# A change to a kernel

A Trainium2 kernel in Tile. Each change is traced through the code before it is run; then its result is given, and at the end why.

## The inputs

From the reference program:

~~~python
D_MODEL = 1024
BATCH = 1
SEQ = 256
DEPTH = 1
DN_HEADS = 8
DN_HEAD_DIM = 128
DN_CONV = 4
DN_CHUNK = 64
NSA_HEADS = 8
NSA_KV_HEADS = 2
NSA_HEAD_DIM = 128
NSA_CMP_LEN = 32
NSA_CMP_STRIDE = 16
NSA_CMP_HIDDEN = 256
NSA_SEL_LEN = 64
NSA_SEL_TOPK = 16
NSA_SEL_QBLOCK = 64
NSA_WINDOW = 512
NSA_WIN_QBLOCK = 128
ROPE_THETA = 500000.0
ROPE_DIM = NSA_HEAD_DIM // 4
D_FF = 2816
FFN_CONV = 3
LN_EPS = 1e-5
RMS_EPS = 1e-6
DEEPNORM_ALPHA = (2.0 * DEPTH) ** 0.25
DEEPNORM_BETA = (8.0 * DEPTH) ** -0.25
DN_WIDTH = DN_HEADS * DN_HEAD_DIM
NSA_WIDTH = NSA_HEADS * NSA_HEAD_DIM
NSA_KV_WIDTH = NSA_KV_HEADS * NSA_HEAD_DIM
IN_SIZES = (DN_WIDTH, DN_WIDTH, DN_WIDTH, DN_WIDTH, DN_HEADS, DN_HEADS,
            NSA_WIDTH, NSA_KV_WIDTH, NSA_KV_WIDTH, NSA_KV_WIDTH, NSA_KV_WIDTH,
            NSA_KV_WIDTH, NSA_KV_WIDTH, 3 * NSA_HEADS, D_MODEL, D_MODEL)
D_IN = sum(IN_SIZES)
kernel_name = "hybrid_gdn_nsa_convglu_deepnorm"
~~~

The reference program's inputs, by name, type and shape:

~~~text
x: float32 [1, 256, 1024]
w_in: float32 [1, 1024, 8744]
dn_conv_w: float32 [1, 4, 3072]
dn_a_log: float32 [1, 8]
dn_dt_bias: float32 [1, 8]
dn_norm_w: float32 [1, 128]
cmp_pos_k: float32 [1, 32, 128]
cmp_pos_v: float32 [1, 32, 128]
cmp_k_w1: float32 [1, 4096, 256]
cmp_k_w2: float32 [1, 256, 128]
cmp_v_w1: float32 [1, 4096, 256]
cmp_v_w2: float32 [1, 256, 128]
w_branch_dn: float32 [1, 1024, 1024]
w_branch_nsa: float32 [1, 1024, 1024]
w_out: float32 [1, 1024, 1024]
ln1_g: float32 [1, 1024]
ln1_b: float32 [1, 1024]
ffn_w_up: float32 [1, 1024, 5632]
ffn_conv_w: float32 [1, 3, 5632]
ffn_conv_b: float32 [1, 5632]
ffn_w_down: float32 [1, 2816, 1024]
ln2_g: float32 [1, 1024]
ln2_b: float32 [1, 1024]
~~~

## The kernel

This version passes the check below. Parts that the changes do not touch are left out, as marked.

~~~python
import math
import concourse.bass as bass
import concourse.tile as tile
from concourse import mybir
F32 = mybir.dt.float32
F32R = mybir.dt.float32r
BF = mybir.dt.bfloat16
AF = mybir.ActivationFunctionType
OP = mybir.AluOpType
AX = mybir.AxisListType
S = 256
D = 1024
H = 8
DH = 128
FF = 2816
NFF = FF // 128
NCMP = 15
LN_EPS = 1e-5
RMS_EPS = 1e-6
ALPHA = 2.0 ** 0.25
SCALE = DH ** -0.5
NEG = -1.0e30
OFF = dict(q=0, k=1024, v=2048, z=3072, b=4096, a=4104, nq=4112, kc=5136, vc=5392, ksl=5648,
           vsl=5904, kwn=6160, vwn=6416, ng=6672, mgd=6696, mgn=7720)
CP = {}
PP = {}
def _slots(table, *items):
    o = 0
    for name, n in items:
        table[name] = (o, n)
        o += n
    return o
N_CP = _slots(CP, ("ident", 128), ("tri", 128), ("blk", 128), ("d0", 128), ("d1", 128), ("strip", 63), ("pick", 16),
              ("mL", 64), ("mQ", 64), ("l16", 64), ("l32", 64), ("bm", 4), ("caus", 128), ("cmask", 30), ("sel", 30), ("ccos", 15), ("csin", 15))
N_PP = _slots(PP, ("cw", 96), ("alog", 4), ("dtb", 4), ("nw", 1), ("pe", 64), ("fcw", 132),
              ("fcb", 44), ("g1", 8), ("b1", 8), ("w2", 512))
N_PA = 169
N_CA = CP["mL"][0]
def head_plan():
    seq = [(n, i) for n in ("k", "q") for i in range(8)] + [(n, i) for n in ("kc", "vc") for i in range(2)]
    body = [("nq", i) for i in range(8)] + [("ksl", 0), ("ksl", 1), ("kwn", 0), ("kwn", 1)]
    body += [("vt", i) for i in range(4)]
    for i, b in enumerate(body):
        seq += [b, ("cmp", i)]
    return seq
HEAD = head_plan()
def plan():
    seq = list(HEAD)
    for n in ("v", "z", "mgd", "mgn", "wd", "wn"):
        seq += [(n, i) for i in range(8)]
    seq += [("wo", i) for i in range(8)]
    for j in range(NFF):
        seq += [("ug", j), ("uv", j)]
        if 0 < j < NFF - 4:
            seq.append(("dn", j - 1))
    seq += [("dn", NFF - 5), ("dn", NFF - 4), ("dn", NFF - 3), ("dn", NFF - 2), ("dn", NFF - 1)]
    return seq
PLAN = plan()
CMP = [i for i, b in enumerate(PLAN) if b[0] == "cmp"]
GEMM = [i for i, b in enumerate(PLAN) if b[0] != "cmp"]
W = dict(p40=1, pgm=2, later=2, rows=1, mask=5, expL=0, expQ=0, vs=2, inv=2, step=1, back=5, lev=1, la=1,
         lb=1, sa=2, sb=1, sc=1, ra=4, rb=3, rc=0, rd=0, lw=0, tw=0, rw=0, ca=2, cb=1, smalls=1, w40=2, t40=1, s1=0, s2=1, wa=1, wb=1,
         wc=0, sv=0, wv=0, lc=0, s3=1, s4=1, ss=0, z=0, on=0, oc=1, sim=1, vb=1, rest=0, zz=1)
WAITS = dict(back0=4, ca0=2, ca1=0, cb0=2, cb1=5, expL0=0, expQ0=0, la0=2, la2=1, la3=3, later0=0, later1=1,
             later3=2, lb0=1, lb1=2, lb2=2, lb3=0, lc0=0, lc1=0, lev0=3, mask0=5, oc0=2, oc1=1, oc2=0, oc3=0,
             on0=0, p400=2, pgm0=3, rb0=4, rest0=2, rows0=1, s10=0, s30=1, s32=1, s34=0, s36=8, s37=0, s41=2,
             s42=3, s43=2, sa2=2, sc0=1, sc2=1, sc3=1, sim0=2, sim2=0, sim3=0, ss0=2, step2=0, sv0=0, t400=1,
             vb0=3, w400=2, wa0=1, wa1=3, wa3=2, wa5=3, wa7=2, wb0=0, wb2=2, wc0=0, wc1=2, wc4=0, wc5=0, wc6=0,
             wv0=4, wv1=0, z0=1, zz0=1)
PUMPS = {}
WO_T = 3
POOL, POOL_END = 768, 20
LAST = 6
EARLY = 4
WARM = 8
BUDGET = 100
CMP_LEAD = 6
class Body:
    def wait(self, name, cost=0):
        self.cost += cost
        n = self.seen.get(name, 0)
        self.seen[name] = n + 1
        for _ in range(WAITS.get(f"{name}{n}", W[name])):
            yield
    def __init__(self, tc, A, out):
        self.tc, self.nc, self.A, self.out = tc, tc.nc, A, out
        self.gens, self.heavy, self.flags, self.cost = [], [], set(), 0
    def pump(self):
        self.cost, held = 0, []
        for g in list(self.gens):
            if g in self.heavy and self.cost >= BUDGET:
                held.append(g)
                continue
            try:
                next(g)
            except StopIteration:
                self.gens.remove(g)
        self.gens = held + [g for g in self.gens if g not in held]
    def drain(self, flag):
        while flag not in self.flags:
            assert self.gens, flag
            self.pump()
    def start(self, g, heavy=False):
        self.gens.append(g)
        if heavy:
            self.heavy.append(g)
    SETS = {AF.Exp: "natural_log_exp_and_others", AF.Ln: "natural_log_exp_and_others", AF.Silu: "silu_and_others",
            AF.Sigmoid: "sigmoid_and_others"}
    table = None
    def tab(self, func):
        t = self.SETS.get(func)
        if t and t != self.table:
            self.nc.scalar.preload_act_table_set(t)
            self.table = t
    def act(self, out, in_, func, **kw):
        self.tab(func)
        self.nc.scalar.activation(out, in_, func, **kw)
    def ps(self, name="ps"):
        return self.psum.tile([128, 512], F32, name=name, tag="s", bufs=4)
    def scr(self, name="scr"):
        return self.work.tile([128, 512], F32, name=name, tag="scr", bufs=3)
    def ps_g(self):
        return self.psum.tile([128, 256], F32, name="pg", tag="g", bufs=2)
    def cp(self, name):
        o, n = CP[name]
        return self.cpk[:, o:o + n]
    def pp(self, name):
        o, n = PP[name]
        return self.ppk[:, o:o + n]
    def small(self, n, name):
        return self.consts.tile([128, n], F32, name=name)
    def dma_chunk(self, n):
        t = self.ring.tile([128, 1024], F32, name="raw", bufs=6)
        self.nc.sync.dma_start(t, self.A["w"][GEMM[n]])
        self.raw[n] = t
    def cmp_slot(self, n):
        return self.AT[:, 1024 * (n % 4):1024 * (n % 4) + 1024]
    def split_chunk(self, i):
# ... lines 139 to 146 left out
        else:
            hi, lo = (self.ring.tile([128, 1024], F32R, name=n, bufs=3) for n in ("hi", "lo"))
            self.split_open += 1
        n = 256 if i == 2 else 1024
        for o in range(0, 1024, n):
            nc.scalar.copy(hi[:, o:o + n], raw[:, o:o + n])
            if i == 2:
                nc.vector.tensor_tensor(lo[:, o:o + n], raw[:, o:o + n], hi[:, o:o + n].bitcast(F32), op=OP.subtract)
        n = POOL if 2 < i < POOL_END else 512 if i >= len(GEMM) - LAST else 1024
        if i != 2:
            nc.vector.tensor_tensor(lo[:, :n], raw[:, :n], hi[:, :n].bitcast(F32), op=OP.subtract)
# ... lines 158 to 161 left out
    def gemm_index(kind, idx):
        return GEMM.index(PLAN.index((kind, idx)))
    def set_alt(self, kind, idx, mem):
        self.alt[self.gemm_index(kind, idx)] = [mem[:, o:o + 1024] for o in (0, 1024)]
    def next_chunk(self, kind, idx):
        i = self.cur
        assert PLAN[GEMM[i]] == (kind, idx), (PLAN[GEMM[i]], kind, idx)
        self.cur += 1
        return self.sp.pop(i)
    def done_chunk(self, kind, idx):
        i = self.gemm_index(kind, idx)
        if i in self.plain:
            del self.plain[i]
        elif i not in self.alt:
            self.split_open -= 1
    def ahead(self, limit=3, most=99):
        while most and self.n_split in self.raw and (self.split_open < limit or self.n_split in self.alt or self.n_split in self.plain):
            self.split_chunk(self.n_split)
            self.n_split += 1
            most -= 1
            self.feed()
        self.feed()
    def defer(self, fn):
        def g():
            yield
            fn()
        self.start(g())
    def feed(self):
        held = lambda: [*self.raw, *(i for i, h in self.plain.items() if h)]
        while self.n_dma < len(GEMM) and self.n_dma - min(held(), default=self.n_dma) < 6:
            self.dma_chunk(self.n_dma)
            self.n_dma += 1
        if self.n_split >= CMP_LEAD and self.n_cmp < 16:
            while self.n_cmp < min(16, self.cmp_done + 4):
                self.nc.sync.dma_start(self.cmp_slot(self.n_cmp), self.A["w"][CMP[self.n_cmp]])
                self.n_cmp += 1
    def setup(self):
        nc, tc = self.nc, self.tc
        A = self.A
# ... lines 201 to 209 left out
        self.X = f.tile([128, 2, 8, 256], F32R, name="X")
        self.Y = f.tile([128, 2, 8, 256], F32R, name="Y")
        self.QK = f.tile([128, 2, 4, 8, 64], F32, name="QK", tag="qk", bufs=1)
        self.WS = f.tile([128, 2048], F32R, name="WS", tag="v", bufs=1)[:, :640].rearrange("p (w k n) -> p w k n", w=2, k=8)
        self.LT = f.tile([128, 4096], F32, name="LT")
        lt = lambda n: self.LT[:, 1024 * n:1024 * n + 1024].rearrange("p (u j) -> p u j", u=16)
        self.L, self.T, self.TT, self.QKT = lt(0), lt(1), lt(2), lt(3)
        self.Z = f.tile([128, 8, 256], F32, name="Z")
        self.KD = f.tile([128, 16, 128], F32, name="KD")
        self.AT = f.tile([128, 4608], F32, name="AT")
        self.NQ = f.tile([128, 8, 256], F32, name="NQ")
        self.KC = f.tile([128, 2, 2, 256], F32, name="KC")
        self.KCC = f.tile([128, 2, NCMP], F32, name="KCC")
        self.VCC = f.tile([NCMP, 2, 128], F32, name="VCC")
        self.VT = f.tile([128, 2, 512], F32, name="VT")
        self.misc = f.tile([128, 2048], F32, name="misc")
        self.ST = f.tile([128, 8, 128], F32, name="ST")
        self.VN = f.tile([128, 2, 4, 128], F32, name="VN")
        self.cpk = c.tile([128, N_CP], F32, name="cpk")
        self.ppk = c.tile([128, N_PP], F32, name="ppk")
        self.first = self.AT[:, :4096].rearrange("p (k c) -> p k c", k=8)
        self.xT = self.first[:, :, :256]
        ws = self.KD.rearrange("p u j -> p (u j)")[:, :320].rearrange("p (k n) -> p k n", k=8)
        self.tab(AF.Silu)
        self.idb = c.tile([128, 128], BF, name="idb")
        self.causb = c.tile([128, 128], BF, name="causb")
# ... lines 236 to 261 left out
    def mm_feat(self, hi, lo, src, half=None):
        nc = self.nc
        pg = self.ps("pg")[:, :256] if self.cur < EARLY else self.ps_g()
        hi = hi.rearrange("p (k m) -> p k m", k=8)
        lo = lo.rearrange("p (k m) -> p k m", k=8)
        for k in range(8):
            nc.tensor.matmul(pg, hi[:, k], src[:, 0, k], start=(k == 0), stop=False)
            nc.tensor.matmul(pg, hi[:, k], src[:, 1, k], start=False, stop=False)
            nc.tensor.matmul(pg, lo[:, k], src[:, 0, k], start=False, stop=(k == 7))
        return pg
    def first_pair(self, kind, evac):
        pgs = [self.ps("pg")[:, :256] for _ in range(2)]
        for k in range(8):
            for n, pg in enumerate(pgs):
                self.nc.tensor.matmul(pg, self.first[:, k, 256 + 128 * n:384 + 128 * n], self.xT[:, k],
                                      start=(k == 0), stop=(k == 7))
        for n, pg in enumerate(pgs):
            evac(pg, n)
            self.ahead(2 + n)
            self.pump()
    def feat(self, kind, idx, src, evac):
        pg = self.mm_feat(*self.next_chunk(kind, idx), src)
        self.done_chunk(kind, idx)
        evac(pg, idx)
        self.ahead()
        for _ in range(PUMPS.get((kind, idx), 1)):
            self.pump()
    def conv(self, pg, dst, cw, b=None):
        nc = self.nc
        n = cw.shape[-1]
        if b is None:
            self.act(dst, pg, AF.Copy, scale=cw[:, n - 1:n])
        else:
            self.act(dst, pg, AF.Identity, scale=cw[:, n - 1:n], bias=b)
        for s in range(1, n):
            nc.vector.scalar_tensor_tensor(dst[:, s:], pg[:, :S - s], cw[:, n - 1 - s:n - s], dst[:, s:],
                                           op0=OP.mult, op1=OP.add)
    def smalls(self):
        nc = self.nc
        ws = self.KD.rearrange("p u j -> p (u j)")[:, :320].rearrange("p (k n) -> p k n", k=8)
        wh, wl = self.WS[:, 0], self.WS[:, 1]
        nc.scalar.copy(wh, ws)
        nc.vector.tensor_tensor(wl, ws, wh.bitcast(F32), op=OP.subtract)
        s40 = self.KD.rearrange("p u j -> p (u j)")[0:40, 512:768]
        yield from self.wait("w40")
        p = self.ps("p40")[0:40, 0:256]
# ... lines 308 to 327 left out
        for e in range(2):
            rows = slice(64 * e, 64 * e + 64)
            src = lambda o: pd[rows, :, :, o + e:o + 8:2].rearrange("p c t a -> p t c a")
            dst = lambda o: ab[rows, o:o + 16].rearrange("p (t c a) -> p t c a", t=2, c=2)
            nc.vector.tensor_scalar(dst(0), src(0), -1.0, None, op0=OP.mult)
            nc.vector.tensor_tensor(dst(16), src(8), self.pp("dtb")[rows, None, None, :].to_broadcast([64, 2, 2, 4]),
                                    op=OP.add)
        nc.vector.tensor_scalar(nb, ab, -1.0, None, op0=OP.mult)
# ... lines 336 to 345 left out
        la = self.small(4, "la")
        self.act(e, nb, AF.Exp, scale=-1.0)
        self.act(ea, self.pp("alog"), AF.Exp)
        self.act(self.gate, sm[:, :, 16:40], AF.Exp, scale=-1.0)
        nc.vector.tensor_scalar(u, e, 1.0, None, op0=OP.add)
        self.act(la, ea, AF.Ln)
# ... lines 352 to 370 left out
        nc.gpsimd.tensor_tensor(g.rearrange("p (c a) -> p c a", a=4), sp[:, 16:32].rearrange("p (c a) -> p c a", a=4),
                                ea[:, None, :].to_broadcast([128, 4, 4]), op=OP.mult)
        yield from self.wait("pgm")
        pgm = self.ps("pgm")
        nc.tensor.matmul(pgm[:, 0:16], self.cp("tri"), g, start=True, stop=True)
        nc.tensor.matmul(pgm[:, 16:32], self.cp("blk"), g, start=True, stop=True)
        for e_ in range(2):
            nc.tensor.matmul(pgm[:, 32 + 16 * e_:48 + 16 * e_],
                             self.cp("blk")[:, 64 * e_:64 * e_ + 1].to_broadcast([128, 128]), g,
                             start=True, stop=True)
        self.G = self.small(32, "G")
# ... lines 382 to 386 left out
        self.flags.add("smalls")
    def norm_sq(self, w, h):
        nc = self.nc
        def slot(h):
            i = (8 * w + h) % 6
            return self.AT[:, 4096 + 256 * (i - 4):4352 + 256 * (i - 4)] if i > 3 else \
                self.VN.rearrange("p w a v -> p (w a v)")[:, 256 * i:256 * i + 256]
        s = self.QK[:, w, :, h]
        nc.gpsimd.tensor_tensor(slot(h).rearrange("p (c t) -> p c t", c=4), s, s, op=OP.mult)
        def later():
            yield from self.wait("later")
            r = 2 * w + h // 4
            for j in range(4):
                nc.tensor.matmul(self.pss[32 * j:32 * j + 32], self.cp("strip")[:, 31 - r:63 - r], slot(h - 3 + j),
                                 start=(r == 0), stop=(r == 3), skip_group_check=True)
            self.n_ss += 1
        if h % 4 == 3:
            self.start(later())
    def delta(self):
        nc = self.nc
        while self.n_ss < 4 or "smalls" not in self.flags:
            yield
        QK, V, KD, L, T, TT, QKT = self.QK, self.V, self.KD, self.L, self.T, self.TT, self.QKT
        G, GL = self.G[:, 0:16], self.G[:, 16:32]
        ssb = self.VN.rearrange("p w a v -> p (w a v)")[:, 0:256]
        nc.scalar.copy(ssb, self.pss)
        yield from self.wait("ss")
        pss = self.ps("pss")[:, :32].rearrange("p (c w a) -> p c w a", c=4, w=2)
        for c in range(4):
            for e in range(2):
                nc.tensor.matmul(pss[64 * e:64 * e + 64, c].rearrange("p w a -> p (w a)"), ssb[:, 64 * c:64 * c + 64],
                                 self.cp("pick")[:, 8 * e:8 * e + 8], start=True, stop=True)
        lnr = self.small(32, "lnr")
        self.act(lnr.rearrange("p (w c a) -> p c w a", w=2, c=4), pss, AF.Ln, bias=self.eps6)
        nc.vector.tensor_scalar(lnr, lnr, -0.5, None, op0=OP.mult)
        rc = self.small(32, "rcat")
        self.nEK, self.EQ = self.small(16, "nEK"), self.small(16, "EQ")
        Rk, Rq, bL = rc[:, 0:16], rc[:, 16:32], self.small(16, "bL")
        nc.vector.tensor_tensor(Rk, lnr[:, 0:16], G, op=OP.subtract)
        nc.vector.scalar_tensor_tensor(Rq, G, math.log(SCALE), lnr[:, 16:32], op0=OP.add, op1=OP.add)
        nc.vector.tensor_tensor(bL, G, self.lnb, op=OP.add)
        nc.vector.tensor_tensor(bL, bL, lnr[:, 0:16], op=OP.add)
        self.act(self.nEK, bL, AF.Exp)
        self.act(self.EQ, Rq, AF.Exp)
        self.act(self.egl, self.egl, AF.Exp)
        nc.vector.tensor_scalar(self.nEK, self.nEK, -1.0, None, op0=OP.mult)
        ce = self.small(32, "ce")
        nc.vector.tensor_tensor(ce[:, 0:16], Rk, GL, op=OP.add)
        nc.vector.tensor_copy(ce[:, 16:32], self.lnb)
        self.act(ce, ce, AF.Exp)
        yield from self.wait("rows")
        pr = self.ps("pr")
        nc.tensor.transpose(pr[0:32, 0:128], rc, self.cp("ident"))
        rrow = self.consts.tile([32, 128], F32, name="rrow")
        nc.vector.tensor_copy(rrow, pr[0:32, 0:128])
        scr = self.dram.tile([2, 2, 16, 64], F32, name="rscr")
        lq = self.LT.rearrange("p (w n) -> p w n", w=4)[:, 0:4:3]
        for w in range(2):
            nc.gpsimd.dma_start(scr[w].rearrange("e u t -> u e t"),
                                rrow[16 * w:16 * w + 16].rearrange("u (e t) -> u e t", e=2))
        yield from self.wait("rw")
        for e in range(2):
            nc.gpsimd.dma_start(lq[64 * e:64 * e + 64], bass.AP(tensor=scr.tensor, offset=scr.offset + 1024 * e,
                                                                ap=[[0, 64], [2048, 2], [1, 1024]]))
        yield from self.wait("mask")
        bc = lambda t, n, m: t[:, :, None].to_broadcast([128, n, m])
        for eng, dst, m, b in ((nc.vector, L, "mL", bL), (nc.gpsimd, QKT, "mQ", Rk)):
            for hf in range(2):
                us = slice(8 * hf, 8 * hf + 8)
                eng.tensor_tensor(dst[:, us], dst[:, us], self.cp(m)[:, None, :].to_broadcast([128, 8, 64]),
                                  op=OP.add)
                eng.tensor_tensor(dst[:, us], dst[:, us], bc(b[:, us], 8, 64), op=OP.add)
        yield from self.wait("expL")
        self.act(L, L, AF.Exp)
        yield from self.wait("expQ")
        self.act(QKT, QKT, AF.Exp)
        for c in range(4):
            us = slice(4 * c, 4 * c + 4)
            tok = slice(64 * c, 64 * c + 64)
            s = self.ps("psim").rearrange("p (u w j) -> p u w j", u=4, w=2)
            for h in range(8):
                nc.tensor.matmul(s[64 * (h % 2):64 * (h % 2) + 64, h // 2], QK[:, 0, c, h], QK[:, :, c, h],
                                 start=True, stop=True)
            pk = self.ps("pk").rearrange("p (u j) -> p u j", u=4)
            for a in range(4):
                nc.tensor.transpose(pk[:, a], QK[:, 0, c, 2 * a:2 * a + 2].rearrange("p h t -> p (h t)"), self.cp("ident"))
            lq = self.LT.rearrange("p (w u j) -> p u w j", w=4, u=16)[:, us, 0:4:3]
            nc.vector.tensor_tensor(lq, s, lq, op=OP.mult)
            nc.vector.tensor_tensor(KD[:, us], pk, bc(ce[:, us], 4, 128), op=OP.mult)
            yield from self.wait("sim", 11)
        def v_side():
            while "v" not in self.flags:
                yield
            yield from self.wait("vs")
            for c0 in (0, 2):
                pvs = []
                for c in (c0, c0 + 1):
                    pv = self.ps("pv").rearrange("p (u j) -> p u j", u=4)
                    pvs.append(pv)
                    for a in range(4):
                        nc.tensor.transpose(pv[:, a], self.VB[:, 4 * c + a], self.cp("ident"))
                for c, pv in zip((c0, c0 + 1), pvs):
                    us = slice(4 * c, 4 * c + 4)
                    nc.vector.tensor_tensor(self.VB[:, us], pv, bc(ce[:, 16 + 4 * c:20 + 4 * c], 4, 128), op=OP.mult)
                yield from self.wait("vb", 7)
            self.flags.add("vb")
# ... lines 493 to 503 left out
        sl = self.dram.tile([16, 128, 16], F32, name="lscr")
        nc.gpsimd.dma_start(sl.rearrange("u p j -> p u j"), Lc)
        yield from self.wait("lw")
        nc.gpsimd.dma_start(vf[:, 256:512], sl.rearrange("u (b i) j -> (u b) (i j)", b=8))
        tmp = self.scr("itmp")
        nc.vector.memset(Xi[:, 0], 0.0)
        nc.vector.memset(vf[:, 512:768:17], 1.0)
        yield from self.wait("inv")
        for j in range(15):
            n, m = 15 - j, j + 1
            t = tmp[:, :n * m].rearrange("p (r c) -> p r c", r=n)
            nc.gpsimd.tensor_tensor(t, Ln[:, j + 1:16, j:j + 1].to_broadcast([128, n, m]),
                                    Xi[:, 0, j:j + 1, 0:m].to_broadcast([128, n, m]), op=OP.mult)
            nc.gpsimd.tensor_tensor(Xi[:, 0, j + 1:16, 0:m], Xi[:, 0, j + 1:16, 0:m], t, op=OP.subtract)
            if j % 3 == 2:
                yield from self.wait("step")
        nc.gpsimd.tensor_copy(Xi[:, 1], Xi[:, 0].rearrange("p r c -> p c r"))
        st = self.dram.tile([2, 16, 128, 16], F32, name="tscr")
# ... lines 522 to 526 left out
        yield from self.wait("back")
        tp = self.LT[:, 1024:3072].rearrange("p (n j) -> p n j", j=64)
        tc = vf[:, 0:512].rearrange("p (n j) -> p n j", j=16)
        for b, eng in enumerate((nc.vector, nc.gpsimd, nc.vector, None)):
            o = tp[:, :, 16 * b:16 * b + 16]
            if eng:
                eng.tensor_scalar(o, tc, bm[:, b:b + 1], None, op0=OP.mult)
            else:
                self.act(o, tc, AF.Copy, scale=bm[:, b:b + 1])
        yield from self.wait("lev")
        def tiles(us):
            for i, u in enumerate(us):
                for e in range(2):
                    yield i, u, slice(64 * e, 64 * e + 64)
        def level(hf, lvl, last):
            us = range(8 * hf, 8 * hf + 8)
            sl = slice(8 * hf, 8 * hf + 8)
            pa = self.ps("pa").rearrange("p (u j) -> p u j", u=8)
            for i, u, r in tiles(us):
                nc.tensor.matmul(pa[r, i], L[r, u], TT[r, u], start=True, stop=True)
            a = self.scr("A").rearrange("p (u j) -> p u j", u=8)
            nc.vector.tensor_tensor(a, pa, self.cp(lvl)[:, None, :].to_broadcast([128, 8, 64]), op=OP.mult)
            yield from self.wait("la", 9)
            pu = self.ps("pu").rearrange("p (u j) -> p u j", u=8)
            for i, u, r in tiles(us):
                nc.tensor.matmul(pu[r, i], T[r, u], a[r, i], start=True, stop=True)
            if not last:
                yield from self.wait("lc", 9)
                pt = self.ps("pt").rearrange("p (u j) -> p u j", u=8)
                for i, u, r in tiles(us):
                    nc.tensor.matmul(pt[r, i], a[r, i], T[r, u], start=True, stop=True)
                nc.vector.tensor_tensor(T[:, sl], T[:, sl], pt, op=OP.subtract)
            nc.vector.tensor_tensor(TT[:, sl], TT[:, sl], pu, op=OP.subtract)
            yield from self.wait("lb", 9)
        def levels(hf):
            yield from level(hf, "l16", False)
            yield from level(hf, "l32", True)
        def rest():
            yield from self.wait("rest")
            yield from levels(1)
            self.flags.add("levels")
# ... lines 568 to 572 left out
    def scan(self):
        nc = self.nc
        QK, VB, KD, ST, VN, TT, QKT = self.QK, self.VB, self.KD, self.ST, self.VN, self.TT, self.QKT
        heads = [(h, h // 2, slice(64 * (h % 2), 64 * (h % 2) + 64)) for h in range(8)]
        for c in range(4):
# ... lines 578 to 580 left out
            tok = slice(64 * c, 64 * c + 64)
            us = slice(4 * c, 4 * c + 4)
            po = self.psum.tile([128, 512], F32, name="po", tag="o", bufs=1).rearrange("p (a v) -> p a v", a=4)
            x = VB[:, us]
            if c:
                px, p1 = (self.ps(n).rearrange("p (a v) -> p a v", a=4) for n in ("px", "po1"))
                for w, p in enumerate((px, p1)):
                    for h, a, r in heads:
                        nc.tensor.matmul(p[r, a], QK[:, w, c, h], ST[:, h], start=True, stop=True)
# ... lines 590 to 604 left out
            if c < 3:
                pks = [self.ps("pkv").rearrange("p (a v) -> p a v", a=4) for _ in range(2)]
                for h, a, r in heads:
                    nc.tensor.matmul(pks[h % 2][:, a], KD[r, 4 * c + a], vn[r, a], start=True, stop=True)
                if c == 0:
                    for e in range(2):
                        nc.scalar.copy(ST[:, e:8:2], pks[e])
                else:
                    for h, a, r in heads:
                        o = 16 * (h % 2) + 4 * c + a
                        nc.vector.scalar_tensor_tensor(ST[:, h], ST[:, h], self.egl[:, o:o + 1], pks[h % 2][:, a],
                                                       op0=OP.mult, op1=OP.add)
            if c == 2:
                self.flags.add("kd")
            for h, a, r in heads:
                nc.tensor.matmul(po[r, a], QKT[r, 4 * c + a], vn[r, a], start=True, stop=True)
            if c:
                nc.vector.tensor_tensor(VB[:, us], po, VB[:, us], op=OP.add)
                po = VB[:, us]
            sq = self.scr("osq").rearrange("p (a v) -> p a v", a=4)
            ss = self.work.tile([128, 4], F32, name="oss", bufs=2)
            for a in range(4):
                self.act(sq[:, a], po[:, a], AF.Square, accum_out=ss[:, a:a + 1])
            self.act(ss, ss, AF.Ln, scale=1.0 / DH, bias=self.eps6)
            self.act(ss, ss, AF.Exp, scale=-0.5)
            nc.vector.tensor_tensor(VB[:, us], po, ss[:, :, None].to_broadcast([128, 4, 128]), op=OP.mult)
            yield from self.wait("sc", 18 if c < 3 else 9)
        self.flags.add("scan")
    def onorms(self):
        while "zs" not in self.flags:
            yield
        self.YD = self.mem.tile([128, 2, 8, 256], F32R, name="YD", tag="qk", bufs=1)
        yield from self.wait("on")
        for c in range(4):
            while c == 3 and "scan" not in self.flags:
                yield
            yield from self.onorm(c)
        self.flags.add("dn")
    def onorm(self, c):
        nc = self.nc
        tok = slice(64 * c, 64 * c + 64)
        pt = self.ps("pot").rearrange("p (a t) -> p a t", a=4)
        for a in range(4):
            nc.tensor.transpose(pt[:, a], self.VB[:, 4 * c + a], self.cp("ident"))
        y = self.scr("y").rearrange("p (h t) -> p h t", h=8)
        nc.vector.scalar_tensor_tensor(y, pt.rearrange("p a (e t) -> p (a e) t", e=2), self.pp("nw"),
                                       self.Z[:, :, tok], op0=OP.mult, op1=OP.mult)
        nc.scalar.copy(self.YD[:, 0, :, tok], y)
        nc.vector.tensor_tensor(self.YD[:, 1, :, tok], y, self.YD[:, 0, :, tok].bitcast(F32), op=OP.subtract)
        yield from self.wait("oc", 4)
    def rope(self):
# ... lines 656 to 658 left out
        AT = self.AT
# ... lines 660 to 669 left out
        nc.vector.tensor_tensor(co, r, co, op=OP.mult)
        nc.vector.stream_shuffle(rs, r, [(i + 16) % 32 for i in range(32)])
        yield from self.wait("rd")
        nc.vector.tensor_tensor(rs, rs, cs[:, 768:], op=OP.mult)
# ... lines 674 to 681 left out
    def pe_view(self, w, half):
        o = (2 * w + half) * 512
        return self.misc[:, o:o + 512].rearrange("p (g t) -> p g t", g=2)
    def evac_cmp(self, w):
        pe = self.pp("pe")
        nc = self.nc
        def evac(pg, g):
            pv = pg.rearrange("p (n l) -> p n l", l=16)
            for half in range(2):
                o = 32 * w + 16 * half
                n = 16 - half
                dst = self.pe_view(w, half)[:, g].rearrange("p (n l) -> p n l", l=16)
                nc.vector.tensor_tensor(dst[:, :n], pv[:, half:], pe[:, o:o + 16][:, None, :].to_broadcast([128, n, 16]),
                                        op=OP.add)
                if half:
                    nc.vector.memset(dst[:, n:], 0.0)
        return evac
    def cmp_chunk(self, i):
# ... lines 700 to 702 left out
        if part == 0:
            self.ph = self.psum.tile([128, 512], F32, name="ph", tag="o", bufs=1)[:, :256]
# ... lines 705 to 710 left out
        if part == 7:
            hp = self.scr("hp")[:, :256]
            nc.scalar.copy(hp, self.ph)
            self.start(self.cmp_end(w, hp))
    def cmp_end(self, w, hp):
# ... lines 716 to 721 left out
        for c in range(2):
            nc.tensor.matmul(pf[:, 30 * c:30 * c + 30], hp[:, 128 * c:128 * c + 128], self.cp("sel"),
                             start=True, stop=True)
        self.act(ex, pf, AF.Exp, scale=-1.0)
        nc.vector.tensor_scalar(ex, ex, 1.0, None, op0=OP.add)
        nc.vector.reciprocal(ex, ex)
# ... lines 728 to 732 left out
        if w == 0:
# ... lines 734 to 738 left out
            sh = self.consts.tile([32, 2, NCMP], F32, name="shc")
            nc.vector.stream_shuffle(sh, kt, [(i + 16) % 32 for i in range(32)])
            for t, m in ((kt, "ccos"), (sh, "csin")):
                nc.vector.tensor_tensor(t, t, self.cp(m)[0:32][:, None, :].to_broadcast([32, 2, NCMP]), op=OP.mult)
            nc.vector.tensor_tensor(kt, kt, sh, op=OP.add)
        else:
            pv = po[0:NCMP, :256].rearrange("p (g d) -> p g d", g=2)
            for g in range(2):
# ... lines 747 to 750 left out
    def attention(self):
# ... lines 752 to 754 left out
        AT = self.AT
        EE = [t.rearrange("p (i b k) -> p i b k", i=4, b=2)
              for t in (AT[:, 0:1024], AT[:, 1024:2048], AT[:, 0:2048], self.KD.rearrange("p u j -> p (u j)"))]
        PT = AT[:, 2048:4096].rearrange("p (b i q) -> p b i q", b=4, i=4)
        PTC = AT[0:NCMP, 4096:4608]
        ident = self.cp("ident")
        ecs = {}
        def soft(n):
            need = ((), (), {"weigh1"}, {"kd"})[n]
            qt, g = divmod(n, 2)
            while not self.flags.issuperset(need):
                yield
            E = EE[n]
            nk = 128 * (qt + 1)
            qs = slice(128 * qt, 128 * qt + 128)
            sums = self.work.tile([128, 3, 4], F32, name="sums", bufs=2)
            ec = self.work.tile([128, 4, NCMP], F32, name="ec", bufs=2)
            ecs[n] = ec
            mc = self.work.tile([128, 4], F32, name="mc", bufs=2)
            for i2 in range(2):
# ... lines 775 to 787 left out
                for i in (2 * i2, 2 * i2 + 1):
# ... lines 789 to 792 left out
                    mx = self.work.tile([128, 2], F32, name="mx", bufs=4)
# ... lines 794 to 813 left out
        def weigh(n):
# ... lines 815 to 843 left out
            po = self.psum.tile([128, 512], F32, name="poa", tag="c", bufs=1)
# ... lines 845 to 857 left out
        def softs():
            for n in range(4):
                yield from soft(n)
# ... lines 861 to 865 left out
    def vtok(self, i):
        nc = self.nc
        if i == 0:
            self.pvt = [self.psum.tile([128, 512], F32, name=f"pvt{t}", tag="g", bufs=2) for t in range(2)]
# ... lines 870 to 879 left out
    def mm_tok(self, pts, hi, lo, src, k0, first, last, t0=0):
        nc = self.nc
        n = hi.shape[1]
        for t, pt in enumerate(pts, t0):
            ts = slice(128 * t, 128 * t + 128)
            for k in range(n):
                nc.tensor.matmul(pt, src[:, 0, k0 + k, ts], hi[:, k], start=(first and k == 0), stop=False)
                nc.tensor.matmul(pt, src[:, 0, k0 + k, ts], lo[:, k], start=False, stop=False)
                nc.tensor.matmul(pt, src[:, 1, k0 + k, ts], hi[:, k], start=False, stop=(last and k == n - 1))
# ... lines 889 to 894 left out
        self.act(y, y, AF.Exp, scale=-0.5)
# ... lines 896 to 901 left out
    def ln_stats(self, bn):
        nc = self.nc
        mv = self.work.tile([128, 4], F32, name="mv", bufs=2)
        nc.vector.bn_aggr(mv[:, 0:2], bn)
        self.rstd(mv)
        nc.vector.scalar_tensor_tensor(mv[:, 3:4], mv[:, 0:1], -1.0, mv[:, 2:3], op0=OP.mult, op1=OP.mult)
        return mv[:, 2:3], mv[:, 3:4]
    def run(self):
        nc, A = self.nc, self.A
        self.setup()
        QK, X, Y = self.QK, self.X, self.Y
# ... lines 913 to 915 left out
        self.pss = self.psum.tile([128, 256], F32, name="pss", tag="c", bufs=1)
        cps = lambda dst: (lambda pg, j: nc.scalar.copy(dst(j), pg))
        def evac_qk(w):
            def evac(pg, h):
                cv = self.scr("cv")[:, :256]
                self.conv(pg, cv, cw[:, 8 * (1 - w) + h])
                def post():
                    self.act(QK[:, w, :, h], cv.rearrange("p (c t) -> p c t", c=4), AF.Silu)
                    self.norm_sq(w, h)
                self.defer(post)
            return evac
        def evac_v(pg, h):
            self.conv(pg, self.Z[:, h], cw[:, 16 + h])
# ... lines 929 to 931 left out
        for kind, j in HEAD:
# ... lines 933 to 942 left out
            if (kind, j) == ("q", 7):
                self.drain("ws")
                self.flags.add("q")
                V = self.V = self.mem.tile([128, 8, 256], F32, name="V", tag="v", bufs=1)
# ... lines 947 to 950 left out
        def silu_v():
            yield from self.wait("sv")
            self.act(V.rearrange("p h t -> p (h t)").rearrange("p (c h t) -> p c h t", c=4, h=8),
                     self.Z.rearrange("p h (c t) -> p c h t", c=4), AF.Silu)
            self.flags.add("v")
# ... lines 956 to 958 left out
        MG = [t.rearrange("p (k t) -> p k t", k=8) for t in (self.misc, self.LT[:, :2048])]
        def silu_z():
            yield from self.wait("z")
            for i in range(2):
                z = Z[:, 4 * i:4 * i + 4]
                self.act(z, z, AF.Silu)
                yield from self.wait("zz")
            self.flags.add("zs")
        def evac_z(pg, j):
            nc.scalar.copy(Z[:, j], pg)
            if j == 7:
                self.start(silu_z())
        Z = self.Z
# ... lines 972 to 980 left out
        def evac(pg, j):
            if j == 0:
                for m in MG:
                    self.act(m, m, AF.Sigmoid)
            nc.vector.tensor_tensor(MG[0][:, j], MG[0][:, j], pg, op=OP.mult)
# ... lines 986 to 991 left out
        def evac(pg, j):
            m = MG[1][:, j]
            nc.vector.tensor_tensor(m, m, pg, op=OP.mult)
            nc.vector.tensor_tensor(m, m, MG[0][:, j], op=OP.add)
            def post():
                nc.scalar.copy(X[:, 0, j], m)
                nc.vector.tensor_tensor(X[:, 1, j], m, X[:, 0, j].bitcast(F32), op=OP.subtract)
            if j < 7:
                self.defer(post)
            else:
                post()
# ... lines 1003 to 1008 left out
        X, Y = Y, X
# ... lines 1010 to 1015 left out
        def wo_mm(hf, i, ts):
            if (hf, i) not in ch:
                ch[hf, i] = [c.rearrange("p (k n) -> p k n", k=2) for c in self.next_chunk("wo", 4 * hf + i)]
            hi, lo = ch[hf, i]
            for t in ts:
                self.mm_tok([pw[t, hf]], hi, lo, Y, 2 * i, i == 0, i == 3, t)
            if ts[-1] == 1:
                self.done_chunk("wo", 4 * hf + i)
                if hf == 0 and i < 3:
                    self.ahead()
        def resid(t, hf, x, p):
            sl = slice(512 * hf, 512 * hf + 512)
            if hf == 0:
                bn[t] = self.work.tile([128, 2, 6], F32, name="bn", bufs=2)
            nc.vector.scalar_tensor_tensor(res[:, t, sl], x[:, t, sl], ALPHA, p[t, hf], op0=OP.mult, op1=OP.add)
            nc.vector.bn_stats(bn[t][:, hf], res[:, t, sl])
# ... lines 1032 to 1041 left out
        def stats1(t):
            resid(t, 1, xk, pw)
            return self.ln_stats(bn[t])
        def trans1(t, qs):
            pts = {}
            for q in qs:
                pts[q] = self.ps("pxt").rearrange("p (k t) -> p k t", k=4)
                for k in range(4):
                    kk = 4 * q + k
                    nc.tensor.transpose(pts[q][:, k], res[:, t, 128 * kk:128 * kk + 128], self.cp("ident"))
            return pts
        def evac1(t, q, pt, eng, kk4=range(4)):
            ts = slice(128 * t, 128 * t + 128)
            for k in kk4:
                kk = 4 * q + k
                if eng is nc.vector:
                    eng.tensor_scalar(x1T[:, kk, ts], pt[:, k], g1[:, kk:kk + 1], b1[:, kk:kk + 1],
                                      op0=OP.mult, op1=OP.add)
                else:
                    self.act(x1T[:, kk, ts], pt[:, k], AF.Identity, scale=g1[:, kk:kk + 1], bias=b1[:, kk:kk + 1])
        def hilo1(t, k0, n, eng):
            ts, ks = slice(128 * t, 128 * t + 128), slice(k0, k0 + n)
            nc.scalar.copy(X[:, 0, ks, ts], x1T[:, ks, ts])
            eng.tensor_tensor(X[:, 1, ks, ts], x1T[:, ks, ts], X[:, 0, ks, ts].bitcast(F32), op=OP.subtract)
        def norm1(t):
            rs, nm = stats1(t)
            nc.vector.tensor_scalar(res[:, t, :512], res[:, t, :512], rs, nm, op0=OP.mult, op1=OP.add)
            self.act(res[:, t, 512:], res[:, t, 512:], AF.Identity, scale=rs, bias=nm)
        pg0 = [self.psum.tile([128, 512], F32, name="pg", tag=t, bufs=1)[:, :256] for t in "oc"]
        def first_up(w, t):
            wt = up0[w].rearrange("p (k m) -> p k m", k=8)
            ts = slice(128 * t, 128 * t + 128)
            for k in range(8):
                nc.tensor.matmul(pg0[w][:, ts], wt[:, k], x1T[:, k, ts], start=(k == 0), stop=(k == 7))
# ... lines 1076 to 1095 left out
        def affine1(n):
            t, sl = n // 4, slice(256 * (n % 4), 256 * (n % 4) + 256)
            nc.gpsimd.tensor_tensor(x1[:, t, sl], res[:, t, sl], lnp[:, 0, sl], op=OP.mult)
            nc.gpsimd.tensor_tensor(x1[:, t, sl], x1[:, t, sl], lnp[:, 1, sl], op=OP.add)
# ... lines 1100 to 1110 left out
        def down_mm(j, n):
            (hi, lo), (fh, fl), (t, o, w) = dch[j], fs[j], parts[n]
            ts, sl = slice(128 * t, 128 * t + 128), slice(o, o + w)
            p = pd[n][:, :w]
            nc.tensor.matmul(p, fh[:, ts], hi[:, sl], start=(j == 0), stop=False)
            nc.tensor.matmul(p, fh[:, ts], lo[:, sl], start=False, stop=False)
            nc.tensor.matmul(p, fl[:, ts], hi[:, sl], start=False, stop=(j == NFF - 1))
        def down(j, ns=range(5)):
            if j == 0:
                for n in range(4):
                    pd[n] = self.ps("pdn")
                pd[4] = self.psum.tile([128, 512], F32, name="pdn", tag="o", bufs=1)
            if j not in dch:
                dch[j] = self.next_chunk("dn", j)
            for n in ns:
                down_mm(j, n)
            if ns[-1] == 4:
                self.done_chunk("dn", j)
                self.ahead(most=1 if j > NFF - 4 else 3)
# ... lines 1130 to 1161 left out
        N = NFF
# ... lines 1163 to 1167 left out
        for n in (2, 3, 4):
            for j in last[1:] if n == 2 else last:
                down(j, (n,))
        def put(t, sl, eng=nc.sync):
            eng.dma_start(self.out[128 * t:128 * t + 128, sl], res[:, t, sl])
        def center(t, mv, sl):
            r = res[:, t, sl]
            nc.vector.scalar_tensor_tensor(r, r, mv[:, 0:1], ln2[:, 0, sl], op0=OP.subtract, op1=OP.mult)
        bn1 = self.work.tile([128, 4, 6], F32, name="bn1", bufs=1)
        def resid1(n):
            _, o, w = parts[n]
            r = res[:, 1, o:o + w]
            nc.vector.scalar_tensor_tensor(r, x1[:, 1, o:o + w], ALPHA, pd[n][:, :w], op0=OP.mult, op1=OP.add)
            for i in range(w // 256):
                nc.vector.bn_stats(bn1[:, o // 256 + i], r[:, 256 * i:256 * i + 256])
        def final_p(t, mv, sl, eng=nc.sync):
            r = res[:, t, sl]
            self.act(r, r, AF.Identity, scale=mv[:, 2:3], bias=mv[:, 3:4])
            nc.gpsimd.tensor_tensor(r, r, ln2[:, 0, sl], op=OP.mult)
            nc.gpsimd.tensor_tensor(r, r, ln2[:, 1, sl], op=OP.add)
            put(t, sl, eng)
        def shift(mv):
            nc.vector.scalar_tensor_tensor(mv[:, 3:4], mv[:, 0:1], -1.0, mv[:, 2:3], op0=OP.mult, op1=OP.mult)
        for hf in range(2):
            resid(0, hf, x1, {(0, 0): pd[0], (0, 1): pd[1]})
        mv = self.work.tile([128, 4], F32, name="mv", bufs=2)
# ... lines 1194 to 1201 left out
        mv = self.work.tile([128, 4], F32, name="mv", bufs=2)
        nc.vector.bn_aggr(mv[:, 0:2], bn1)
        self.rstd(mv, [lambda o=o, w=w: center(1, mv, slice(o, o + w)) for o, w in ((0, 512), (512, 256), (768, 256))])
        for sl, eng in ((slice(0, 640), nc.scalar), (slice(640, 1024), nc.sync)):
# ... lines 1206 to 1208 left out
def block_kernel(tc, A, out):
    b = Body(tc, A, out)
    with tc.tile_pool(name="consts", bufs=1) as b.consts, \
            tc.tile_pool(name="mem", bufs=1) as b.mem, \
            tc.tile_pool(name="ring", bufs=1) as b.ring, \
            tc.tile_pool(name="work", bufs=1) as b.work, \
            tc.tile_pool(name="dram", bufs=1, space=bass.MemoryType.DRAM) as b.dram, \
            tc.tile_pool(name="psum", bufs=1, space=bass.MemoryType.PSUM) as b.psum, \
            tc.manual_schedule():
        b.run()
def _layout(i):
# ... lines 1220 to 1227 left out
    def feat(w, c0):
        return w[:, c0:c0 + 128].reshape(8, 128, 128).transpose(1, 0, 2).reshape(128, 1024)
    def tok(w, k0):
        return w[k0:k0 + 256].reshape(2, 128, 512).transpose(1, 0, 2).reshape(128, 1024)
# ... lines 1232 to 1263 left out
    cp = np.zeros((128, N_CP), f)
    def put(t, table, name, v):
        o, n = table[name]
        v = np.asarray(v, f)
        t[:v.shape[0], o:o + n] = v
# ... lines 1269 to 1282 left out
    put(cp, CP, "strip", np.tile(np.arange(63) == 31, (128, 1)))
# ... lines 1284 to 1288 left out
    def angles(pos):
        a = (pos.astype(f)[None, :] * inv[:, None]).astype(f)
        cs, sn = np.cos(a).astype(f), np.sin(a).astype(f)
        return np.concatenate([cs, cs], 0), np.concatenate([-sn, sn], 0)
# ... lines 1293 to 1296 left out
    out["rope"] = np.concatenate([np.tile(ct, (4, 3)), np.tile(st, (4, 3))], 1)
# ... lines 1298 to 1313 left out
def kernel(**inputs):
# ... lines 1315 to 1320 left out
    for n, a in arrays.items():
        feeds[f"in_{n}"] = a
        A[n] = nc.dram_tensor(f"in_{n}", a.shape, mybir.dt.from_np(a.dtype), kind="ExternalInput").ap()
    out = nc.dram_tensor("out_0", (S, D), F32, kind="ExternalOutput").ap()
# ... lines 1325 to 1329 left out
~~~

## The check

Each version is built for the chip and then run in the instruction-level simulator with its race detector on. The run must end, and the outputs must be finite and agree with the reference within bounds. A version can fail by a data race, a semaphore race, a deadlock, NaN or inf, wrong values, a read of memory that it has not written, or a refusal by the build. The simulator fills memory that was never written with NaN and refuses most reads of bytes that still belong to an earlier tile. Tile gives a tile its slot at its first write; tiles of one tag take their slots in the order in which the code first writes them, while other ready work may be reordered; a deadlock over slots is found when the kernel is built.

## Change 1, to the kernel above

~~~diff
--- before.py
+++ after.py
@@ -61,8 +61,8 @@
 W = dict(p40=1, pgm=2, later=2, rows=1, mask=5, expL=0, expQ=0, vs=2, inv=2, step=1, back=5, lev=1, la=1,
          lb=1, sa=2, sb=1, sc=1, ra=4, rb=3, rc=0, rd=0, lw=0, tw=0, rw=0, ca=2, cb=1, smalls=1, w40=2, t40=1, s1=0, s2=1, wa=1, wb=1,
          wc=0, sv=0, wv=0, lc=0, s3=1, s4=1, ss=0, z=0, on=0, oc=1, sim=1, vb=1, rest=0, zz=1)
-WAITS = dict(back0=4, ca0=2, ca1=0, cb0=2, cb1=5, expL0=0, expQ0=0, la0=2, la2=1, la3=3, later0=0, later1=1,
-             later3=2, lb0=1, lb1=2, lb2=2, lb3=0, lc0=0, lc1=0, lev0=3, mask0=5, oc0=2, oc1=1, oc2=0, oc3=0,
+WAITS = dict(back0=4, ca0=2, ca1=0, cb0=2, cb1=5, expL0=0, expQ0=1, la0=2, la2=1, la3=3, later0=0, later1=1,
+             later3=2, lb0=1, lb1=2, lb2=2, lb3=0, lc0=0, lc1=0, lev0=3, mask0=3, oc0=2, oc1=1, oc2=0, oc3=0,
              on0=0, p400=2, pgm0=3, rb0=4, rest0=2, rows0=1, s10=0, s30=1, s32=1, s34=0, s36=8, s37=0, s41=2,
              s42=3, s43=2, sa2=2, sc0=1, sc2=1, sc3=1, sim0=2, sim2=0, sim3=0, ss0=2, step2=0, sv0=0, t400=1,
              vb0=3, w400=2, wa0=1, wa1=3, wa3=2, wa5=3, wa7=2, wb0=0, wb2=2, wc0=0, wc1=2, wc4=0, wc5=0, wc6=0,
@@ -408,6 +408,7 @@
             yield
         QK, V, KD, L, T, TT, QKT = self.QK, self.V, self.KD, self.L, self.T, self.TT, self.QKT
         G, GL = self.G[:, 0:16], self.G[:, 16:32]
+        nc.gpsimd.memset(self.LT[:, 1024:3072], 0.0)
         ssb = self.VN.rearrange("p w a v -> p (w a v)")[:, 0:256]
         nc.scalar.copy(ssb, self.pss)
         yield from self.wait("ss")
@@ -439,27 +440,27 @@
         nc.tensor.transpose(pr[0:32, 0:128], rc, self.cp("ident"))
         rrow = self.consts.tile([32, 128], F32, name="rrow")
         nc.vector.tensor_copy(rrow, pr[0:32, 0:128])
-        scr = self.dram.tile([2, 2, 16, 64], F32, name="rscr")
-        lq = self.LT.rearrange("p (w n) -> p w n", w=4)[:, 0:4:3]
-        for w in range(2):
-            nc.gpsimd.dma_start(scr[w].rearrange("e u t -> u e t"),
-                                rrow[16 * w:16 * w + 16].rearrange("u (e t) -> u e t", e=2))
+        scr = self.dram.tile([2, 32, 64], F32, name="rscr")
+        seed = self.LT[:, 1024:3072]
+        nc.gpsimd.dma_start(scr.rearrange("e u t -> u e t"), rrow.rearrange("u (e t) -> u e t", e=2))
         yield from self.wait("rw")
         for e in range(2):
-            nc.gpsimd.dma_start(lq[64 * e:64 * e + 64], bass.AP(tensor=scr.tensor, offset=scr.offset + 1024 * e,
-                                                                ap=[[0, 64], [2048, 2], [1, 1024]]))
-        yield from self.wait("mask")
+            nc.gpsimd.dma_start(seed[64 * e:64 * e + 33:32], bass.AP(tensor=scr.tensor, offset=scr.offset + 2048 * e,
+                                                                     ap=[[0, 2], [1, 2048]]))
         bc = lambda t, n, m: t[:, :, None].to_broadcast([128, n, m])
-        for eng, dst, m, b in ((nc.vector, L, "mL", bL), (nc.gpsimd, QKT, "mQ", Rk)):
+        kd = self.KD.rearrange("p u j -> p (u j)").rearrange("p (w u j) -> p w u j", w=2, u=16)
+        for w, (m, b) in enumerate((("mL", bL), ("mQ", Rk))):
             for hf in range(2):
                 us = slice(8 * hf, 8 * hf + 8)
-                eng.tensor_tensor(dst[:, us], dst[:, us], self.cp(m)[:, None, :].to_broadcast([128, 8, 64]),
-                                  op=OP.add)
-                eng.tensor_tensor(dst[:, us], dst[:, us], bc(b[:, us], 8, 64), op=OP.add)
-        yield from self.wait("expL")
-        self.act(L, L, AF.Exp)
-        yield from self.wait("expQ")
-        self.act(QKT, QKT, AF.Exp)
+                nc.gpsimd.tensor_tensor(kd[:, w, us], self.cp(m)[:, None, :].to_broadcast([128, 8, 64]),
+                                        bc(b[:, us], 8, 64), op=OP.add)
+        yield from self.wait("mask")
+        for w, dst in enumerate((L, QKT)):
+            flat = dst.rearrange("p u j -> p (u j)")
+            nc.vector.stream_shuffle(flat, seed[:, 1024 * w:1024 * w + 1024], [0] * 32)
+            nc.vector.tensor_tensor(dst, dst, kd[:, w], op=OP.add)
+            yield from self.wait("expQ" if w else "expL")
+            self.act(dst, dst, AF.Exp)
         for c in range(4):
             us = slice(4 * c, 4 * c + 4)
             tok = slice(64 * c, 64 * c + 64)
~~~

### Trace

1. The diff, hunk by hunk.
- Hunk 1: `expQ0` goes from 0 to 1 and `mask0` from 5 to 3. These are pump counts and alter only where `delta` interleaves with other traced work.
- Hunk 2: a new GpSimd memset of `LT[:, 1024:3072]`, the bytes of `T` and `TT`.
- Hunk 3: `scr` becomes `[2, 32, 64]`, filled by one DMA. Two DMAs write `seed` on `64e:64e+33:32`. GpSimd writes mask plus bias into all of `KD` as `kd`. A `stream_shuffle` with mask `[0] * 32` fills `L` and `QKT`, followed by a VectorE add and the Exp. No pool tag, PSUM bank or tile size on chip changes.

2. The memset. Is it legal, and does it destroy live data? `LT` is SBUF, fp32, and the slice is 128 partitions by 2048 columns, so GpSimd may write it. The printed writers of the bytes of `T` and `TT` in `delta` are the two new DMAs into `seed`, `tp = self.LT[:, 1024:3072]` after `wait("back")` and the `level` updates, all later than the memset. `MG[1]` is `LT[:, :2048]`, used at the mgn chunks, far later in `PLAN`. Any use of `LT` in `setup` (lines 236 to 261) is left out, and so are the calls of `set_alt`. Among printed lines nothing holds data there at this point. After the memset all 128 partitions of `seed` hold 0.0, so the shuffle's full-height read meets written bytes.

3. The first DMA. `rrow` is `[32, 128]`: row u is column u of `rc` (0 to 15 `Rk`, 16 to 31 `Rq`), column `64e + t`. Source `u (e t) -> u e t` is `[32, 2, 64]`; destination `e u t -> u e t` of `[2, 32, 64]` is also `[32, 2, 64]`. Element (u, e, t) lands at `2048e + 64u + t`: (0,0,0) at 0, (16,0,0) at 1024, (31,1,63) at 2048 + 1984 + 63 = 4095. All 4096 elements are written once.

4. The second DMAs, source side. `offset + 2048 * e` with `[[0, 2], [1, 2048]]` reads 0 to 2047 for e = 0 and 2048 to 4095 for e = 1, twice each. The Trainium skill, DMA: Bandwidth & Descriptors, allows a source to repeat. It also warns that two DMAs on one queue are not ordered, so the read of `scr` needs the completion of step 3's DMA. The read AP names `tensor=scr.tensor`, and its ranges lie inside the 4096 elements written, which gives Tile a read-after-write on that tile.

5. The second DMAs, destination side. `seed[0:33:32]` is partitions 0 and 32; `seed[64:97:32]` is 64 and 96. Each row is 2048 elements, matching `[2, 2048]`; the bytes are 4096 to 12288 of a 16384-byte row, inside `LT`. Is a partition step of 32 legal? The Trainium skill, SBUF — State Buffer, states that dim 0 must step exactly one row for a compute engine's operand, and refers DMAs to their own rule. That rule takes the partition from dim 0 and faults only later dims that step partitions or run past the row. Here the step sits in dim 0 and the later dim is `[1, 2048]` within the row. Whether a dim 0 step of 32 is accepted on a DMA, the Trainium skill does not say. This remains an open risk of refusal, not a shown fault.

6. Memset against DMA. Both write `LT[{0,32,64,96}, 1024:3072]`, the memset traced first. Both go through the same tile, so the write-after-write edge puts the DMA behind the memset's completion.

7. The shuffle. The existing calls use 32-entry masks such as `(i + 16) % 32`, a permutation within 32 partitions. With `[0] * 32`, partitions 0 to 31 take partition 0, 32 to 63 take 32, 64 to 95 take 64, 96 to 127 take 96: exactly the four rows written. Partitions 0 to 63 get e = 0, 64 to 127 get e = 1. For w = 0 it reads `LT[:, 1024:2048]` and writes `L` at 0 to 1024; for w = 1 it reads 2048 to 3072 and writes `QKT` at 3072 to 4096. Input and output are disjoint, `[128, 1024]` fp32, in SBUF. The 32-partition form is printed at `sh`; the height of `rs` in `rope` is left out.

8. Values against the old code. Old `scr[w, e, u, t]` sat at `2048w + 1024e + 64u + t`, and `lq[64e + p, w, 64u + t]` received `rrow[16w + u, 64e + t]`, w = 0 in `L`, w = 1 in `QKT`. New: seed column `1024w + 64u + t` holds `scr[e, 16w + u, t]`, the same element. Check w = 1, e = 1, u = 5, t = 7: both give `rrow[21, 71]` in `QKT[64:128, 5, 7]`. The sum changes from (row + mask) + bias to row + (mask + bias). Where a mask entry is 0 the result is identical; where it is hugely negative both exponentiate to 0. The mask values in `_layout` are left out, and any other finite value differs only by rounding.

9. `kd`. The view is `[128, 2, 16, 64]` = 2048 columns, all of `KD` (16 × 128). Trips: (0,0) writes 0 to 511, (0,1) 512 to 1023, (1,0) 1024 to 1535, (1,1) 1536 to 2047. So `kd[:, w]` is fully written before its read. Earlier tenants are `ws` (0 to 319) and `s40` (512 to 767), both in `smalls`, and `delta` begins only once `"smalls"` is in `flags`. The later `KD[:, us]` writes come in the c loop, traced after both adds. `EE[3]` uses `KD` only after flag `"kd"`, set in `scan` at c = 2.

10. Neighbours on each engine. On GpSimd the four `kd` writes have disjoint outputs and read `bL`, `Rk` and `cpk`, none written by GpSimd in printed lines; each core stays on its own partitions. On VectorE the shuffle is followed by an add that reads its output, a same-engine read-after-write on tile `LT`, for which Tile emits the semaphore; the code is outside any `tile_critical`. The add's two SBUF inputs, `dst` and `kd[:, w]`, both start at partition 0, which rules out the cross-quadrant hang.

11. Later writers of `seed`. `tp` is written after `wait("back")`, which follows DMAs built from `Lc` (defined in lines 493 to 503, left out). In trace order these writes follow both shuffles in the same generator, so the write-after-read edge holds.

12. Removed waits and new timing. No flag or drain goes with the removed block. Yields before: mask 5, expL 0, expQ 0, total 5. After: 3 + 0 + 1 = 4. The c loop, and what follows it in `delta` up to the next flag gate, start one pump earlier. Could tag `"s"` (4 slots) deadlock? Each `psim` and `pk` is written and read within one trip with no yield between, so both are released without depending on later traced work. `v_side` and `onorms` are gated by flags; gates in `scan` and `attention` are partly left out.

13. Weighing. Shapes, offsets and values match the old path, every new read has a prior write, and each reuse of `LT` and `KD` is ordered through tile tracking. No certain fault is shown. The possible ones, by order met: refusal of the stepped DMA destination at build, then an effect of the one-pump shift in unseen lines. The riskiest new access is the shuffle's read of all 128 partitions of `seed` when the DMAs fill only four; `nc.gpsimd.memset(self.LT[:, 1024:3072], 0.0)` closes it. The forecast is a pass.

Verdict before the run: it passes the check (chance of passing: 77 in 100).

### Result

The version passed the check.

## Why change 1 passed

A near version read memory that it had not written, or went out of bounds:

~~~text
RuntimeError: Attempt to read data for sbuf tensor LT_78 (id: 10) accessed memory that's partially uninitialized
~~~

From that version to this one:

~~~diff
--- before.py
+++ after.py
@@ -409,4 +409,5 @@
         QK, V, KD, L, T, TT, QKT = self.QK, self.V, self.KD, self.L, self.T, self.TT, self.QKT
         G, GL = self.G[:, 0:16], self.G[:, 16:32]
+        nc.gpsimd.memset(self.LT[:, 1024:3072], 0.0)
         ssb = self.VN.rearrange("p w a v -> p (w a v)")[:, 0:256]
         nc.scalar.copy(ssb, self.pss)
~~~

The weakest place is `nc.vector.stream_shuffle(flat, seed[:, 1024 * w:1024 * w + 1024], [0] * 32)`. Its input names all 128 partitions, while the DMAs to `seed[64 * e:64 * e + 33:32]` fill partitions 0, 32, 64 and 96, so 124 get no DMA data. `nc.gpsimd.memset(self.LT[:, 1024:3072], 0.0)` writes all 128 partitions of those 2048 columns first, and Tile orders memset, DMAs and shuffle through tile `LT`.

The near version lacks only that line and stopped with "sbuf tensor LT_78 (id: 10) accessed memory that's partially uninitialized". The message names the tensor, not the instruction; the shuffle is likely the reader, being the first printed read of these columns.

The rule comes from the check and the message: bytes named by the access pattern of a `stream_shuffle`'s input must have been written, even where the mask `[0] * 32` discards them. The earlier kernel needed no memset: its DMA wrote `lq[64 * e:64 * e + 64]` on every partition, and `tp` was written in full before `level` read it.

Values hold because seed column 1024w + 64u + t carries `scr[e, 16w + u, t]`, the element the old path delivered. The stepped DMA destination on a chip is not run.

The trace in hindsight. Steps 2 and 13 decided it: the shuffle reads 128 partitions, the DMAs fill four, the memset covers the rest. The pass settles, for the build and the simulator, step 5's doubt about the partition step of 32 and step 12's one-pump shift (5 yields to 4); the chip is not run. Step 2 rested on left-out lines of `setup` and left-out calls of `set_alt`, step 7 on an inferred 128-partition shuffle behaviour, step 8 on left-out mask values, step 11 on the left-out `Lc`, step 12 on partly left-out gates in `scan` and `attention`.

To carry over. When a full-height broadcast DMA is replaced by a DMA to a few partitions plus an on-chip `stream_shuffle`, compare the partitions that the shuffle's input names with those written. In the simulator every named partition needs a prior write, whatever the mask selects.
